# A change to a kernel

A Trainium2 kernel in raw Bass. Each change is traced through the code before it is run; then its result is given, and at the end why.

## The inputs

From the reference program:

~~~python
D_MODEL = 1024
BATCH = 1
SEQ = 512
DEPTH = 2
GRID_W = 64
CTX_LEN = 256
N_MIXERS = 2
N_FNET_LAYERS = (DEPTH + 1) // 2
N_RWKV_LAYERS = DEPTH // 2
N_VRES_LAYERS = N_RWKV_LAYERS - 1
FNET_GROUPS = 4
FNET_GROUP_DIM = D_MODEL // FNET_GROUPS
HEAD_SIZE = 64
N_HEADS = D_MODEL // HEAD_SIZE
D_DECAY_LORA = 64
D_AAA_LORA = 64
D_MV_LORA = 32
D_GATE_LORA = 128
N_DIRS = 2
N_EXPERTS = 16
D_EXPERT = 1024
CAPACITY_FACTOR = 2
NORM_EPS = 1e-6
LNX_EPS = 64e-5
HEAD_DIM = 64
N_GROUP_HEADS = 4
GROUP_WIDTH = N_GROUP_HEADS * HEAD_DIM
MIX_WIDTH = 4 * GROUP_WIDTH
MLA_Q_RANK = 256
MLA_KV_RANK = 128
MLA_NOPE = 64
MLA_ROPE = 32
MLA_V = 64
SWA_KV_HEADS = 2
SWA_WINDOW = 128
IDX_HEADS = 8
IDX_DIM = 32
DSA_TOPK = 256
FOX_HEADS = 4
D_FF = 4 * D_MODEL
ROPE_THETA = 10000.0
Q_BLOCK = 128
EPS = 1e-6
IN_WIDTH = sum(IN_SPLITS)
_drawn_inputs = setup_inputs
def setup_inputs(seed=0):
    out = dict(first_inputs(seed))
    for name, value in second_inputs(seed + 1).items():
        if name != "x":
            out[name + "_2"] = value
    return out
def setup_inputs(seed=0):
    import zlib
    import numpy as np
    out = dict(_drawn_inputs(seed))
    spreads = {}
    factors = {'ada_b': 3.033,
     'fnet_bo': 7.535,
     'rw_w1': 3.38,
     'rw_w2': 3.361,
     'rw_lnx_b': 8.0,
     'mla_q_norm_2': 8.0,
     'mla_kv_norm_2': 5.794,
     'swa_sinks_2': 8.0,
     'fox_b_f_2': 3.88}
    for name, (base, spread) in spreads.items():
        noise = np.random.default_rng([zlib.crc32(name.encode()), seed]).standard_normal(out[name].shape)
        drawn = base * np.exp(spread * noise) if base else spread * noise
        out[name] = __import__('jax').numpy.asarray(drawn.astype(out[name].dtype))
    for name, factor in factors.items():
        out[name] = (out[name] * factor).astype(out[name].dtype)
    return out
~~~

## The kernel

This version passes the check below. Parts that the changes do not touch are left out, as marked.

~~~python
import concourse.bass as bass
from concourse import mybir
from contextlib import ExitStack, contextmanager
import itertools
import math
import numpy as np
D = 1024
KT = D // 128
NX, NC = 512, 256
NE = 16
CAPX, CAPC = 2 * NX // NE, 2 * NC // NE
FILL = CAPX + CAPC
# ... lines 13 to 20 left out
HEADS = 4
# ... lines 22 to 27 left out
for _name, _w in [("c", 16), ("ada_b", 96), ("norm_g", 32), ("fnet_bo", 8), ("final_g", 8), ("mix", 48),
                  ("rwp", 81), ("router", 256), ("layer2", 54), ("final2", 8)]:
    VEC[_name] = (_n, _n + _w)
# ... lines 31 to 34 left out
for _name, _w in [("ident", 128), ("ones", 128), ("headones", 128), ("iota_row", CAPX), ("rows", 6),
                  ("chunk", 780), ("level", 12 * CH), ("strict", 2 * CH), ("incl", 2 * CH),
                   ("eye2", CH)]:
    TAB1[_name] = (_n, _n + _w)
# ... lines 39 to 42 left out
for _name, _w in [("cos64", 512), ("sin64", 512), ("cos32", 512), ("sin32", 512), ("rot64", 128), ("rot32", 128),
                  ("causal", 512), ("hide", 256), ("hidden", 512), ("upto", 512)]:
    TAB2[_name] = (_n, _n + _w)
# ... lines 46 to 49 left out
for _name, _w in [("C", 2 * 129), ("S", 2 * 128), ("cx", 2 * 257), ("cc", 129), ("sx", 2 * 255), ("sc", 127), ("alt", 386), ("w128", 1024)]:
    FN[_name] = (_n, _n + _w)
    _n += _w
assert _n <= 4096
PER = {
    "expert_ctx": dict(slab=12, fed=1),
    "expert": dict(slab=6, more=6, fed=1),
# ... lines 57 to 62 left out
for _d in range(2):
    _a = 1 - _d
    _zs = iter([("z", _a, _j) for _j in range(1, NCH)])
# ... lines 66 to 68 left out
    RK_PE += [("L", _d, _l, _g) for _l in range(LOOPED) for _g in range(2)]
# ... lines 70 to 75 left out
    _zs = iter([("z", _a, _j) for _j in range(1, NCH - 1)])
# ... lines 77 to 85 left out
    LV_DVE += [("T", _d, 0, _b) for _b in range(3)] + [("T", _d, _l, _g) for _l in range(1, LEVELS + 1) for _g in range(2)]
    LV_ACT += [("mv", _d, 2)] + [("HT", _d, _l, _g) for _l in range(1, LEVELS) for _g in range(2)]
    LV_POOL += [("ni", _d, _b) for _b in range(3)]
# ... lines 89 to 92 left out
for _name in RK_PE:
    _k, _rest = _name[0], _name[1:]
    if _k == "pre":
        RK_READ[_name] = {(1, 0)[_rest[1]]: [("act", (("pw", "pwc")[_rest[1]], _rest[0]))],
                          (5, 2)[_rest[1]]: [("act", (("pa", "pac")[_rest[1]], _rest[0]))]}
    elif _k == "z":
        RK_READ[_name] = {6: [("dve", _name)]} if _rest[1] < 11 else {}
        if _rest[1] == GC:
            RK_READ[_name][7] = [("dve", ("yf", _rest[0]))]
    elif _k == "kv":
        RK_READ[_name] = {(3, 0, 3)[_rest[1]]: [("dve", ("bc",) + _rest)]}
        if _rest[1]:
            RK_READ[_name][(None, 2, 4)[_rest[1]]] = [("dve", ("y",) + _rest)]
    elif _k in ("bc", "y"):
        RK_READ[_name] = {}
    elif _k == "sb":
        RK_READ[_name] = {_b: [("act", ("nt",) + _rest), ("act", ("ba",) + _rest)] for _b in (4, 5)}
    elif _k == "sk":
        RK_READ[_name] = {_b: [("dve", ("kt",) + _rest)] for _b in (0, 1)}
    elif _k == "L":
        _d, _l, _g = _rest
        RK_READ[_name] = {4 * _g + _b: [("lvd", ("T", _d, _l + 1, _g))] if _b < 2 else [("lva", ("HT", _d, _l + 1, _g))] for _b in range(4)}
    elif _k == "HT":
        RK_READ[_name] = {(2, 0)[_rest[2]] + _b: [("lvd", ("T", _rest[0], LEVELS, _rest[2]))] for _b in range(2)}
    else:
        _by = {"mean": ("dve", ("cen",)), "gate": ("dve", ("res",)), "x0": ("lvd", ("T", _rest[0], 0, _rest[-1]) if _k == "x0" else ())}
        _by.update({"mv": ("lva", _name)} if _rest[-1:] == (2,) else {})
        _by.update({_q: ("dve", _name) for _q in ("ar", "bonus")})
        RK_READ[_name] = {RK_BANK[_k][_rest[-1] if _rest else 0]: [_by.get(_k, ("act", _name))]}
RK_FREE, _last = {}, {}
for _before in (1, 0):
    for _name in RK_PE:
        RK_FREE[_name] = {_b: [(_e, _s, _was - _before) for _e, _s in _steps] for _b in RK_READ[_name] if _b in _last
                          for _was, _steps in [_last[_b]]}
        for _b, _steps in RK_READ[_name].items():
            _last[_b] = (_before, _steps)
def rk_count(order, p, name):
    return p * len(order) + (len(order) + place_in(order, name))
def lv_count(order, p, name):
    return p * len(order) + place_in(order, name) + LV_FIRST * (order is LV_ACT)
VARIANTS = ("mla", "swa", "fox", "dsa")
ATTENTION = [(_v, _i) for _v in VARIANTS for _i in range(NX // 128)]
AT_PE, AT_DVE, AT_ACT = [], [], []
def _index(i, half):
    return [("ix", i, h) for h in range(4 * half, 4 * half + 4)]
AT_PE += [("vtb", 0), ("vtb", 1), ("x", "cqi0"), ("x", "cqi1"), ("rot", "cqi0"), ("x", "cki"), ("rot", "cqi1"), ("x", "acq0"),
          ("rot", "cki"), ("x", "acq1")] + _index(1, 0) + [("x", "ackv")] + _index(1, 1) + [("x", "akr"), ("ss", 0), ("ss", 1)]
AT_PE += _index(2, 0) + [("x", "bk")] + _index(2, 1) + [("rot", "akr"), ("x", "bq0"), ("rot", "bk")] + _index(3, 0)
# ... lines 141 to 152 stand in the diff
AT_DVE += [("r", "qr0"), ("r", "qr1"), ("r", "bq1"), ("keep", 1), ("keep", 2), ("u", "cq0"), ("u", "cq1"), ("r", "cq0")]
AT_DVE += [("u", "ck0"), ("r", "cq1"), ("u", "ck1"), ("r", "ck0"), ("r", "ck1"), ("keep", 3)] + [("red", 0, _h) for _h in range(HEADS)]
# ... lines 155 to 170 stand in the diff
    if _name in (("uq", 2), ("uq", 3)):
        _by = ("dve", "u", TURNED[4 + _name[1]])
    if _k == "ss":
        _by = ("act", "root")
    AT_BANK[_name] = _b
    AT_FREE[_name] = [_read[_b]] if _b in _read else []
    _read[_b] = _by
class Steps:
    def __init__(self, order):
        self.order, self.last = order, 0
    def next(self, *name):
        at = place_in(self.order, name)
        n, self.last = at - self.last, at
        assert n > 0, name
        return n
    def one(self, *name):
        n = self.next(*name)
        assert n == 1, name
        return n
    def rest(self):
        n, self.last = len(self.order) - self.last, 0
        return n
class Tally:
    def __init__(self):
        self.n = 0
        self.loops = []
    def at(self, more=0):
        v = self.n + more
        for i, per in self.loops:
            v = i * per + v
        return v
EX_PE = {
    True: ["xs0", "xs1", "xsc", "putx", "putc", "g0", "u0", "g1", "T0", "u1", "T1", "d0", "d1",
           "sx0", "sx1", "sx2", "sx3", "sc0", "sx4", "sx5", "sx6", "sx7", "sc1"],
    False: ["xs0", "xs1", "putx", "g0", "u0", "g1", "T0", "u1", "T1", "d0", "d1"] + [f"sx{_f}" for _f in range(8)],
# ... lines 206 to 234 left out
class Side:
    def __init__(self, eng, K):
        self.eng, self.K = eng, K
        self.t = {k: Tally() for k in ("slab", "filled", "fed", "asked", "answered", "nd", "na", "np", "more")}
        self.bank, self.width = 0, 8
# ... lines 240 to 247 left out
        self.bank = 0
# ... lines 249 to 256 left out
    def source(self):
        return "more" if self.doubled and (self.t["slab"].n + self.t["more"].n) % (2 * RING) >= RING else "slab"
    def slot(self):
        name = self.source()
        return self.t[name].n % RING + (RING if name == "more" else 0)
# ... lines 262 to 272 left out
    def loop(self, name, turns):
        first = {k: t.n for k, t in self.t.items()}
        with self.eng.Fori(0, turns) as i:
            for k, t in self.t.items():
                t.loops.append((i, PER.get(name, {}).get(k, 0)))
            yield i
            for k, t in self.t.items():
                t.loops.pop()
                got = t.n - first[k]
                if got and got != PER.get(name, {}).get(k, 0):
                    self.K.wrong.add((name, k, got))
                if got:
                    t.n = first[k] + PER.get(name, {}).get(k, 0) * turns
def build(nc, slabs_d, vecs_d, tabs1_d, tabs2_d, aux_d, lora_d, x_d, ctx_d, out_d, kv_d):
    f32 = mybir.dt.float32
    ALU = mybir.AluOpType
    ACT = mybir.ActivationFunctionType
    AX = mybir.AxisListType.X
    stack = ExitStack()
    with stack:
        def sb(name, shape):
            return stack.enter_context(nc.sbuf_tensor(name, shape, f32))
        def sem(name):
            return stack.enter_context(nc.semaphore(name))
        ring = [sb(f"ring{s}", [128, KT, HALF]) for s in range(RING)]
        resx, resc = sb("resx", [128, KT, NX]), sb("resc", [128, KT, NC])
        hx, hc = sb("hx", [128, KT, NX]), sb("hc", [128, KT, NC])
        vecs, tabs1 = sb("vecs_sb", [128, NVEC]), sb("tabs1_sb", [128, NTAB1])
        mod = sb("mod", [128, 2, 6, KT, 2])
        mods = mod[:, :, :, :, :].rearrange("p l j k c -> p (l j k) c")
        cell = sb("cell", [1, 1])[:, :]
        tiny = sb("tiny", [128, 1])[:, :]
        work = sb("work", [128, WORK])
        PB = stack.enter_context(nc.psum_tensor("bank", [128, 8, 512], f32))
        P = [PB[:, i, :] for i in range(8)]
        slab_loaded = [sem(f"slab_loaded{s}") for s in range(2 * RING)]
        at_pe, at_dve, at_act, pe_steps, dve_steps = (sem(n) for n in ("at_pe", "at_dve", "at_act", "pe_steps", "dve_steps"))
        rk_pe, rk_dve, rk_act, rk_pool = (sem(n) for n in ("rk_pe", "rk_dve", "rk_act", "rk_pool"))
        kv_staged, kv_stored, k_loaded, v_loaded, g_loaded = (sem(n) for n in ("kv_staged", "kv_stored", "k_loaded", "v_loaded", "g_loaded"))
        ex_filled, ex_drained, ex_drained_act = (sem(n) for n in ("ex_filled", "ex_drained", "ex_drained_act"))
        norm_dve, norm_act, norm_pe, norm_pool = (sem(n) for n in ("norm_dve", "norm_act", "norm_pe", "norm_pool"))
        final_squared, gain_squared, final_added, final_summed = (sem(n) for n in ("final_squared", "gain_squared", "final_added", "final_summed"))
        squares_added, early_added = sem("squares_added"), sem("early_added")
        late_summed, late_copied, late_turned, late_placed, late_ready = (sem(n) for n in ("late_summed", "late_copied", "late_turned", "late_placed", "late_ready"))
        mix_filled, mix_drained = sem("mix_filled"), sem("mix_drained")
        ff_pe, ff_act, ff_drained, ff_made, ff_pool, ff_turned = (sem(n) for n in ("ff_pe", "ff_act", "ff_drained", "ff_made", "ff_pool", "ff_turned"))
        tok_filled, tok_drained, rows_stored = (sem(n) for n in ("tok_filled", "tok_drained", "rows_stored"))
        scattered, rows_back, act_steps = (sem(n) for n in ("scattered", "rows_back", "act_steps"))
        index_summed, index_ready, gathered, pool_steps = (sem(n) for n in ("index_summed", "index_ready", "gathered", "pool_steps"))
        slab_used, filled, drained, fed, mix_used = (sem(n) for n in ("slab_used", "filled", "drained", "fed", "mix_used"))
        asked, answered, tables_loaded, aux_loaded, stored = (sem(n) for n in ("asked", "answered", "tables_loaded", "aux_loaded", "stored"))
        class K:
            wrong = set()
            banks = P
        def vec(name):
            return vecs[:, VEC[name][0]:VEC[name][1]]
        def tab(name):
            return tabs1[:, TAB1[name][0]:TAB1[name][1]]
        def cut(whole, at, *shape):
            n = math.prod(shape)
            v = whole[:, at:at + n]
            if len(shape) == 2:
                v = v.rearrange("p (a b) -> p a b", a=shape[0])
            if len(shape) == 3:
                v = v.rearrange("p (a b c) -> p a b c", a=shape[0], b=shape[1])
            return v
# ... lines 339 to 500 left out
        S, o = cut(work, o, HEADS, NX), o + HEADS * NX
        PT, o = cut(work, o, HEADS, NX), o + HEADS * NX
# ... lines 503 to 540 left out
        cumk = rcf.rearrange("p (h n) -> p h n", h=HEADS)
        o = 1536
        aux = hcf[:, 0:o]
        pv, o = cut(hcf, o, 27), o + 32
        lf, o = cut(hcf, o, 4, HEADS), o + 16
        le, o = cut(hcf, o, 4, HEADS), o + 16
        sink, o = cut(hcf, o, HEADS), o + HEADS
        small, t8 = cut(hcf, o, 2), cut(hcf, o + 8, 8)
        o += 16
        lows, sums, esink = ([cut(hcf, o + at + HEADS * j, HEADS) for j in range(2)] for at in (0, 8, 16))
        rstd2, final_inv, final_root = (PT[:, j, :] for j in range(3))
        OT = hx
        VARIANTS_OUT = ("mla", "swa", "dsa", "fox")
        def span(v, i):
            return (128 * max(0, i - 1) if v == "swa" else 0), 128 * (i + 1)
        TURN = {"cqi0": (Fm, 10, 32, None), "cqi1": (Fm, 11, 32, None), "cki": (Fm, 17, 32, None), "akr": (Fm, 16, 32, None),
                "bk": (Fm, 5, 64, None), "bq0": (Fm, 3, 64, -64 ** -0.5), "bq1": (Fm, 4, 64, -64 ** -0.5),
                "qr0": (QR, 0, 32, -96 ** -0.5), "qr1": (QR, 1, 32, -96 ** -0.5), "cq0": (Fm, 6, 64, -64 ** -0.5),
                "cq1": (Fm, 7, 64, -64 ** -0.5), "ck0": (Fm, 8, 64, None), "ck1": (Fm, 9, 64, None)}
        PLAIN = {"acq0": 0, "acq1": 1, "ackv": 2, "dq0": 12, "dq1": 13, "dk0": 14, "dk1": 15}
        def rows_of(h):
            return slice(64 * (h % 2), 64 * (h % 2) + 64)
        def factors(v, h):
            return {"mla": [(QN[:, h // 2, :], KN[:, h // 2, :]), (QR[:, h // 2, :], Fm[:, 16, :])],
                    "swa": [(Fm[:, 3 + h // 2, :], Fm[:, 5, :])], "dsa": [(Fm[:, 6 + h // 2, :], Fm[:, 8 + h // 2, :])],
                    "fox": [(Fm[:, 12 + h // 2, :], Fm[:, 14 + h // 2, :])]}[v]
        def values(v, h):
            return {"mla": (VA, 64 * h), "swa": (VT, 64 * (h % 2)), "dsa": (VT, 128 + 64 * h), "fox": (VT, 384 + 64 * h)}[v]
        def at_done(engine, l, *name):
            order, count = {"pe": (AT_PE, at_pe), "dve": (AT_DVE, at_dve), "act": (AT_ACT, at_act)}[engine]
            return count, l * len(order) + place_in(order, name)
        def at_bank(*name):
            return P[AT_BANK[name]]
        CHAIN = [tuple(range(NCH)), (3, 2, 1, 0) + tuple(range(NCH - 1, 3, -1))]
        BATCHES = [slice(GC * b, GC * b + GC) for b in range(3)]
        def ex_count(order, l, i, name, first=0):
            per = {c: len(order[c]) if isinstance(order, dict) else len(order) for c in (True, False)}
            names = order[l == 0] if isinstance(order, dict) else order
            return i * per[l == 0] + (first + (NE // 2 * per[True] if l else 0) + place_in(names, name))
        def ex_pe(l, i, name):
            return ex_count(EX_PE, l, i, name)
        def ex_dve(l, i, name):
            return ex_count(EX_DVE, l, i, name, len(EX_DVE[True]))
        def ex_act(l, i, name):
            return ex_count(EX_ACT, l, i, name)
        def ex_bank(l, name):
            return P[EX_BANK[l == 0][name][0]]
        MIX = {"w": 1, "a": 4, "g": 5, "k": 2, "v": 3, "r": 0}
        LORA = [(0, NC, NX, "w"), (1, 0, NC, "w"), (2, NC, NX, "a"), (3, 0, NC, "a"), (4, NC, NX, "g")]
        WIDE = [(what, half) for what in "kvr" for half in range(2)]
        def wide(what, half):
            if what == "r":
                return [(((2, 3, 0, 1), (6, 7, 2, 3))[half][m4], m4, NC, NX) for m4 in range(4)]
            return [(2 * m4 + q, m4, at, n) for m4 in range(4) for q, (at, n) in enumerate(((NC, NX), (0, NC)))]
        DECAY = -math.exp(-0.5)
        CHUNKED = "p (c n) -> p c n"
        def rk_done(engine, p, *name):
            order = {"pe": RK_PE, "dve": RK_DVE, "act": RK_ACT, "pool": RK_POOL}[engine]
            return {"pe": rk_pe, "dve": rk_dve, "act": rk_act, "pool": rk_pool}[engine], rk_count(order, p, name)
        def lv_done(engine, p, *name):
            order = {"lvd": LV_DVE, "lva": LV_ACT, "lvp": LV_POOL}[engine]
            return {"lvd": lv_dve, "lva": lv_act, "lvp": lv_pool}[engine], lv_count(order, p, name)
        def rk_bank(*name):
# ... lines 604 to 608 left out
        def score_banks(name):
            b = {"sb": 4, "sk": 0}[name]
            return PB[:, b:b + 2, :].rearrange("p x n -> p (x n)")
        def factor_copies(name, kind):
            b, at = {"sb": 4, "sk": 0}[name], {"key": 128, "a": 384}[kind]
            return PB[:, b:b + 2, at:at + 128].rearrange("p x (c n) -> p x c n", c=2)
        PAIRED = "p (q i) n -> p q i n"
        def level_banks(kind, g):
            b = {"H": (0, 4), "HT": (2, 6), "last": (2, 0)}[kind][g]
            return PB[:, b:b + 2, 0:3 * CH].rearrange("p x (i n) -> p x i n", i=3)
# ... lines 619 to 711 left out
        def _(pe):
# ... lines 713 to 876 left out
            def moe(l, ctx):
# ... lines 878 to 948 left out
                def experts(i, by_dma=False):
# ... lines 950 to 984 left out
                    def turned(h):
                        bx = bank(f"T{h}x")
                        for q in range(4):
                            m = pe.transpose(bx[:, q * 128:(q + 1) * 128], hidx[:, q * 128:(q + 1) * 128], ident)
                        if ctx:
                            bcx = bank(f"T{h}c")
# ... lines 991 to 1124 left out
            def banks(p, *name, after=()):
# ... lines 1126 to 1128 left out
                for engine in ("dve", "act", "pool"):
                    order = {"dve": RK_DVE, "act": RK_ACT, "pool": RK_POOL}[engine]
                    last = max(((-step[1], place_in(order, step[2:])) for step in list(after) + freed if step[0] == engine), default=None)
                    if last:
                        pe.wait_ge(*rk_done(engine, p + last[0], *order[last[1] - 1]))
                for engine, order in (("lvd", LV_DVE), ("lva", LV_ACT), ("lvp", LV_POOL)):
                    last = max(((-step[1], place_in(order, step[2:])) for step in list(after) + freed if step[0] == engine), default=None)
# ... lines 1136 to 1141 left out
            def turned_inverse(p, d, b):
                out, = banks(p, "x0", d, b, after=[("lvp", 0, "ni", d, b)])
                other, = banks(p, "mv", d, b, after=[("act", 1, "vt", 1), ("dve", 1 - d, "mt", d, b)])
# ... lines 1145 to 1165 left out
            def key_sums(p, h):
                at, n = ((0, NC), (NC, NX))[h]
                out, = banks(p, "kn", h, after=[("act", 0, "kq"), *[("act", 0, "pac", 0)] * (p < 0)])
# ... lines 1169 to 1171 left out
            def head_sums(p, name, x, engine, step):
                out, = banks(p, name, after=[(engine, 0) + step])
                mm(out[:, :], headones, x, 0, 1).then_inc(rk_pe, rk.next(name))
            def gate_product(p):
                pe.wait_ge(g_loaded, p * 16 + 16)
                out, = banks(p, "gate", after=[("act", 0, "var")])
# ... lines 1178 to 1182 left out
            def looped_levels(p, d):
                ts, hs = lv_count(LV_DVE, p, ("T", d, 0, 0)), lv_count(LV_ACT, p, ("HT", d, 1, 0))
                banks(p, "L", d, 0, 0)
# ... lines 1186 to 1192 left out
                for l in range(LOOPED):
                    for g in range(2):
                        rk.one("L", d, l, g)
            def last_level(p, d, g):
                banks(p, "HT", d, LOOPED, g, after=[("lvd", 0, "T", d, LOOPED, g), ("lva", 0, "HT", d, LOOPED, g)])
                level_products(level_banks("last", g), TL, NT[d], g).then_inc(rk_pe, rk.one("HT", d, LOOPED, g))
            def chain(p, d, j):
                c = CHAIN[d][j]
                out = banks(p, "z", d, j, after=[("dve", d, "zi", d) if j == 1 else ("dve", 0, "z", d, j - 1)]
# ... lines 1202 to 1207 left out
            def scores(p, d, b, between=None):
                banks(p, "sb", d, b, after=[("pool", 0, "dec", d, b), ("dve", 0, "ara", d)])
# ... lines 1210 to 1232 left out
            def inverse_times(p, d, b):
                out, = banks(p, "wu", d, b, after=[("lvd", 0, "T", d, LEVELS, int(b > 0)), ("lva" if b == 2 else "act", 0, "mv", d, b)])
# ... lines 1235 to 1242 left out
            def chunk_products(p, d, b, beside=None):
                out, = banks(p, "ar", d, b, after=[("act", 0, "wu", d, b)] + [("pool", 0, "qm", d, b)] * (b > 0))
# ... lines 1245 to 1363 left out
            kept_warm(P[0], 1)
            gate_product(KT)
            kept_warm(P[0], 1)
            pe.wait_ge(*rk_done("dve", KT, "res"))
            me.first_bank()
            me.width = 7
            dense_summed([(Rx[:, 1:KT + 1, :], NX)], [(sqx3, P[7], NX)], 2)
            me.width = 8
            moe(1, False)
            for n, k in enumerate((0, 2, 4, 6, 7)):
                if k < 6:
                    pe.wait_ge(final_added, n + 1)
                else:
                    pe.wait_ge(final_squared, k + 1)
                m = mm(P[0][:, :], ones, sq2[:, k, :], n, 5)
            m.then_inc(norm_pe, me.add("np"))
            for n, k in enumerate((0, 2, 4, 6)):
                pe.wait_ge(final_added, n + 4)
                m = mm(P[7][:, :], ones, sq_gain[:, k, :], n, 4)
            m.then_inc(final_summed, 1)
            kept_warm(P[1], 2)
            me.t["np"].n += 1
            me.t["na"].n += 2 * KT + 1
            me.t["nd"].n += 2 * KT
            def at_ready(l, *name, after=()):
                for engine, order in (("dve", AT_DVE), ("act", AT_ACT)):
                    last = max((place_in(order, step[1:]) for step in list(after) + AT_FREE.get(name, []) if step[0] == engine), default=0)
                    if last:
                        pe.wait_ge(*at_done(engine, l, *order[last - 1]))
                pe.sem_inc(pe_steps)
                return P[AT_BANK[name]] if name in AT_BANK else None
            def at_slab():
                pe.wait_ge(slab_loaded[me.slot()], me.landed())
                return me.next_slab()
            with me.loop("layer", 2) as l:
                ak = Steps(AT_PE)
                def product(name, w, c0):
                    out = at_ready(l, "x", name)
                    for k in range(KT):
                        m = mm(out[:, :], w[:, k, c0:c0 + 128], hx[:, k, :], k, KT)
                    m.then_inc(at_pe, ak.one("x", name))
                def by_token(out, w, c0, n, tt):
                    for k in range(KT):
                        m = mm(out, hx[:, k, tt * 128:(tt + 1) * 128], w[:, k, c0:c0 + n], k, KT)
                    return m
                def rotated(name):
                    out = at_ready(l, "rot", name, after=[("dve", "u", name)])
                    mm(out[:, :], tab2(f"rot{TURN[name][2]}"), sines[TURNED.index(name) % 3], 0, 1).then_inc(at_pe, ak.one("rot", name))
                def index_scores(i, half):
                    n = 128 * (i + 1)
                    for h in range(4 * half, 4 * half + 4):
                        out = at_ready(l, "ix", i, h, after=[("dve", "r", "cki")])
                        rows = slice(32 * (h % 4), 32 * (h % 4) + 32)
                        mm(out[:, 0:n], Fm[rows, 10 + h // 4, 128 * i:128 * i + 128], Fm[rows, 17, 0:n], 0, 1).then_inc(at_pe, ak.one("ix", i, h))
                def low_rank(j):
                    out = at_ready(l, "uq", j, after=[("dve", "nrm")])
                    if j < 4:
                        for k in range(2):
                            m = mm(out[:, :], uq[:, k, j * 128:(j + 1) * 128], Fm[:, k, :], k, 2)
                    else:
                        m = mm(out[:, :], ukv[:, (j - 4) * 128:(j - 3) * 128], Fm[:, 2, :], 0, 1)
                    m.then_inc(at_pe, ak.one("uq", j))
                def forgets(h):
                    out = at_ready(l, "fg", h, after=[("dve", "lf", 2)])
# ... lines 1428 to 1430 left out
                def logits(u, pair):
                    v, i = ATTENTION[u]
                    k0, k1 = span(v, i)
                    n = k1 - k0
                    outs = [at_ready(l, "L", u, h) for h in pair]
                    parts = len(factors(v, 0))
                    for part in range(parts):
                        for out, h in zip(outs, pair):
                            q, key = factors(v, h)[part]
                            m = pe.matmul(out[:, 0:n], q[rows_of(h), 128 * i:128 * i + 128], key[rows_of(h), k0:k1], start=(part == 0), stop=(part == parts - 1 and v != "fox"))
                            if part == parts - 1 and v != "fox":
                                m.then_inc(at_pe, ak.one("L", u, h))
                    if v == "fox":
                        for out, h in zip(outs, pair):
                            pe.matmul(out[:, n - 128:n], ident, tab2("hidden")[:, 384:512], start=False, stop=True).then_inc(at_pe, ak.one("L", u, h))
                def turned(u, h):
                    v, i = ATTENTION[u]
                    k0, k1 = span(v, i)
                    out = at_ready(l, "T", u, h, after=[("act", "exp", u, h)])
                    for a in range(0, k1 - k0, 128):
                        m = pe.transpose(out[:, a:a + 128], S[:, h, a:a + 128], ident)
                    m.then_inc(at_pe, ak.one("T", u, h))
                def times_values(u, pair):
# ... lines 1454 to 1456 left out
                    out = at_ready(l, "A", u, after=[("act", "pt", u, h) for h in pair])
# ... lines 1458 to 1464 left out
                def roots_spread(u):
                    out = at_ready(l, "R", u, after=[("dve", "rs", u)])
                    for h in range(HEADS):
                        m = mm(head_place(out, h), sums[u % 2][:, h:h + 1].to_broadcast([128, 64]), ident, 0, 1)
                    m.then_inc(at_pe, ak.one("R", u))
# ... lines 1470 to 1476 left out
                for j in range(2):
                    out = at_ready(l, "vtb", j)
# ... lines 1479 to 1496 left out
                product("akr", w, 0)
                for j, tiles in enumerate(((0, 1), (2,))):
                    out = at_ready(l, "ss", j, after=[("act", "x", "ackv")])
# ... lines 1500 to 1505 left out
                rotated("akr")
# ... lines 1507 to 1510 left out
                uq = aux[:, 0:1024].rearrange("p (k n) -> p k n", k=2)
# ... lines 1512 to 1514 left out
                for j in range(2):
                    out = at_ready(l, "va", j)
# ... lines 1517 to 1520 left out
                product("bq1", w, 384)
                pe.drain().then_inc(slab_used, 1)
                index_scores(3, 1)
                rotated("qr0")
                w = at_slab()
                for tt in range(4):
                    out = at_ready(l, "vta", tt)
                    by_token(out[:, :], w, 0, 512, tt).then_inc(at_pe, ak.one("vta", tt))
                    if tt == 0:
                        rotated("qr1")
                        rotated("bq1")
                    elif tt == 1:
                        forgets(0)
                        forgets(1)
                    elif tt == 2:
                        forgets(2)
                        forgets(3)
                pe.drain().then_inc(slab_used, 1)
                w = at_slab()
                product("cq0", w, 0)
                product("cq1", w, 128)
                rotated("cq0")
                product("ck0", w, 256)
                rotated("cq1")
                product("ck1", w, 384)
                pe.drain().then_inc(slab_used, 1)
                rotated("ck0")
                w = at_slab()
# ... lines 1549 to 1571 stand in the diff
                pe.wait_ge(*at_done("dve", l, "ev", len(ATTENTION) - 1))
                me.first_bank()
                me.width = 7
                dense_summed([(OT, NX)], [(sq2, P[7], NX)], l * 2 + 3)
                me.width = 8
                me.t["na"].n += 1
                me.t["nd"].n += 2 * KT
                pe.wait_ge(drained, me.first_bank())
                def block_of(n, a, sums, b, ready=None, turned=None, made=None, last=True):
                    def term(name, left, right, each=None):
                        count = left.shape[1]
                        for k in range(count):
                            if each:
                                each(k)
                            m = mm(ff_result(n, name), left[:, k, :], right[:, k, :], k, count)
                            if name == "p3" and k == 0 and last:
                                m.then_inc(slab_used, 1)
                        return m
                    def summed(step):
                        pe.wait_ge(ff_pool, l * (4 * FF) + (4 * n + step))
                        if turned:
                            pe.wait_ge(ff_turned, l * 4 + step)
                    if n >= 2:
                        pe.wait_ge(ff_drained, l * FF + (n - 1))
                    term("p1", a["a11"], b["b11"], ready and ready(0))
                    term("p2", a["a12"], b["b21"], ready and ready(1))
                    summed(1)
                    if made is not None:
# ... lines 1600 to 1634 left out
        def _(act):
# ... lines 1636 to 1684 left out
            def moe(l, ctx):
# ... lines 1686 to 1707 left out
                def experts(i, by_dma=False):
# ... lines 1709 to 1714 left out
                    def turned(h):
                        act.wait_ge(ex_filled, ex_pe(l, i, f"T{h}"))
                        if ctx:
# ... lines 1718 to 1724 left out
                            act.activation(hidTc[:, 4 * h:4 * h + 4, :].rearrange("p (a c) n -> p c a n", a=2),
                                           ex_bank(l, f"T{h}c")[:, 0:256].rearrange("p (c a n) -> p c a n", c=2, a=2), ACT.Copy)
                        act.activation(hidTx[:, 4 * h:4 * h + 4, :], ex_bank(l, f"T{h}x")[:, :].rearrange("p (q n) -> p q n", q=4),
# ... lines 1728 to 1765 left out
            def copied(p, dst, src, *name, scale=1.0):
                act.wait_ge(*rk_done("pe", p, *({"nt": "sb", "ba": "sb"}.get(name[0], name[0]),) + name[1:]))
# ... lines 1768 to 1834 left out
            def level_copies(p, d, l):
                for g in range(2):
                    act.wait_ge(*rk_done("pe", p, "L", d, l - 1, g))
# ... lines 1838 to 1946 left out
            with me.loop("layer", 2) as l:
# ... lines 1948 to 1951 left out
                ak = Steps(AT_ACT)
# ... lines 1953 to 1970 left out
                def exponentials(u, pair):
                    v, i = ATTENTION[u]
                    n = span(v, i)[1] - span(v, i)[0]
                    for h in pair:
                        low = lows[u % 2][:, h:h + 1]
                        act.wait_ge(*at_done("dve", l, "red", u, h))
                        if v == "swa":
                            act.activation(esink[u % 2][:, h:h + 1], pv[:, 19 + h:20 + h], ACT.Exp, bias=low)
                        act.activation(S[:, h, 0:n], at_bank("L", u, h)[:, 0:n], ACT.Exp, bias=low, scale=-1.0, accum_out=sums[u % 2][:, h:h + 1])
                        act.drain().then_inc(at_act, ak.one("exp", u, h))
                def weights_back(u, h):
# ... lines 1982 to 1984 left out
                    act.wait_ge(*at_done("pe", l, "T", u, h))
                    act.activation(copied_to, at_bank("T", u, h)[:, 0:n], ACT.Copy).then_inc(at_act, ak.one("pt", u, h))
                def roots_back(u):
                    act.wait_ge(*at_done("pe", l, "R", u))
                    if u > 0:
                        act.wait_ge(*at_done("dve", l, "ev", u - 1))
                    act.activation(spread, at_bank("R", u)[:, 0:256], ACT.Copy).then_inc(at_act, ak.one("rb", u))
# ... lines 1992 to 1996 left out
                act.wait_ge(*at_done("dve", l, "lf", 1))
                act.activation(le, le, ACT.Ln).then_inc(at_act, ak.one("lfl"))
                squared("acq1")
                relu_of(1, 0)
                squared("ackv")
                relu_of(1, 1)
                act.wait_ge(*at_done("pe", l, "ss", 1))
                act.activation(S[:, 0, :], at_bank("ss", 0)[:, :], ACT.Ln, bias=small[:, 0:1], scale=1.0 / 256)
                act.activation(S[:, 1, :], at_bank("ss", 1)[:, :], ACT.Ln, bias=small[:, 0:1], scale=1.0 / 128)
                act.drain()
                act.activation(S[:, 0:2, :], S[:, 0:2, :], ACT.Exp, scale=-0.5).then_inc(at_act, ak.one("root"))
                relu_of(2, 0)
                relu_of(2, 1)
                relu_of(3, 0)
                for j in range(2):
                    copied(QN[:, j, :], at_bank("uq", j)[:, :], "uq", j, scale=-96 ** -0.5)
                for j in range(2):
                    copied(KN[:, j, :], at_bank("uq", 4 + j)[:, :], "uq", 4 + j)
                for j in range(2):
                    token_rows(VA, "va", j, 256)
                relu_of(3, 1)
                for tt in range(2):
                    copied(VT[:, tt, 0:512], at_bank("vta", tt)[:, :], "vta", tt)
                copied(cumk[:, 0, :], at_bank("fg", 0)[:, :], "fg", 0)
                copied(cumk[:, 1, :], at_bank("fg", 1)[:, :], "fg", 1)
                copied(VT[:, 2, 0:512], at_bank("vta", 2)[:, :], "vta", 2)
                copied(cumk[:, 2, :], at_bank("fg", 2)[:, :], "fg", 2)
# ... lines 2024 to 2040 stand in the diff
                me.t["nd"].n += KT
                for n in range(FF):
                    if n > FF - 4:
                        for k in (2 * (n - FF + 3), 2 * (n - FF + 3) + 1):
                            tile_square(k, [(resx, hx)])
                    act.wait_ge(ff_pe, l * FF + (n + 1))
                    if n:
                        act.wait_ge(ff_drained, l * FF + n)
                    act.activation(keep1, ff_result(n, "p1"), ACT.Copy).then_inc(ff_act, 1)
                    act.activation(keep4, ff_result(n, "p4"), ACT.Copy).then_inc(ff_act, 1)
                for k in (KT - 2, KT - 1):
                    tile_square(k, [(resx, hx)])
            root(rstd2, [(P[7], NX)])
            for k in range(KT):
                act.wait_ge(norm_dve, me.next("nd"))
                act.dma_start(out_d[128 * k:128 * k + 128, :], hx[:, k, :]).then_inc(stored, 16)
            act.wait_ge(stored, 16 * KT)
        @block.vector
        def _(v):
            me = Side(v, K)
            t = me.t
            def pass_on():
                v.memset(cell, 0.0)
            def tt(out, a, b, op):
                v.tensor_tensor(out, a, b, op)
            def ts(out, a, s1, op0, s2=None, op1=None):
                if op1 is None:
# ... lines 2068 to 2368 left out
            def step_of(p, d, l, g):
                v.wait_ge(*rk_done("pe", p, "L", d, l - 1, g))
# ... lines 2371 to 2588 left out
            with me.loop("layer", 2) as l:
# ... lines 2590 to 2599 left out
                def joined(name):
                    dst, j, d, scale = TURN[name]
                    v.wait_ge(*at_done("pe", l, "rot", name))
                    v.tensor_tensor(dst[:, j, :], dst[:, j, :], at_bank("rot", name)[:, :], ALU.add).then_inc(at_dve, ak.one("r", name))
# ... lines 2604 to 2621 left out
                def lowest(u, h):
# ... lines 2623 to 2625 left out
                    v.wait_ge(*at_done("pe", l, "L", u, h))
# ... lines 2627 to 2635 left out
                    bank = at_bank("L", u, h)[:, 0:n]
# ... lines 2637 to 2642 left out
                def roots_of(u):
                    v.wait_ge(*at_done("act", l, "exp", u, HEADS - 1))
# ... lines 2645 to 2648 left out
                def rows_out(u):
                    va, i = ATTENTION[u]
                    j = 2 * VARIANTS_OUT.index(va)
                    v.wait_ge(*at_done("pe", l, "A", u))
                    v.wait_ge(*at_done("act", l, "rb", u))
                    v.tensor_tensor(OT[:, j:j + 2, 128 * i:128 * i + 128], at_bank("A", u)[:, 0:256].rearrange("p (a n) -> p a n", a=2),
# ... lines 2655 to 2681 left out
                taken("akr", ("x", "akr"))
# ... lines 2683 to 2686 left out
                joined("akr")
# ... lines 2688 to 2694 left out
                taken("qr0", ("uq", 2))
                taken("qr1", ("uq", 3))
# ... lines 2697 to 2702 left out
                joined("qr1")
# ... lines 2704 to 2717 left out
                taken("ck1", ("x", "ck1"))
                joined("ck0")
                rounds(3, 3)
                joined("ck1")
                rounds(3, 3)
                hidden(3)
                for h in range(HEADS):
                    lowest(0, h)
                for u in range(len(ATTENTION)):
                    roots_of(u)
                    for h in range(HEADS):
# ... lines 2729 to 2978 left out
def shape_tables():
# ... lines 2980 to 3001 left out
    for d in (64, 32):
# ... lines 3003 to 3006 left out
        rot = np.zeros((128, 128))
        for r in range(128):
            if r % d < half:
                rot[r + half, r] = -1.0
            else:
                rot[r - half, r] = 1.0
        t2[f"rot{d}"] = rot
# ... lines 3014 to 3031 left out
    for name, T, at in (("x", 512, 0), ("c", 256, 257)):
        half = T // 2
        r = 1.0 / math.sqrt(T * 256)
        weight = np.where(np.arange(half) == 0, r, 2 * r)[:, None]
        put("c" + name, np.cos(angles(np.arange(half), np.arange(half + 1), T)) * weight, half + 1)
        put("s" + name, -np.sin(angles(np.arange(1, half), np.arange(1, half), T)) * 2 * r, half - 1)
        first[int(name == "c"), FN["alt"][0] + at:FN["alt"][0] + at + half + 1] = r * (-1.0) ** np.arange(half + 1)
    return pack(t1, TAB1), pack(t2, TAB2), first.astype(f)
def lay_out(i):
# ... lines 3041 to 3091 left out
    (acq, ackv, akr, bq, bk, bv, cq, ck, cv, cqi, cki, cw, dq, dk, dv, df) = cols
    swap = np.concatenate([np.arange(64 * h, 64 * h + 64) for h in (0, 2, 1, 3)])
    order = np.concatenate([dv[128:], cw, df, cqi, np.zeros(116, int), np.tile(cki, 4), acq, ackv, np.tile(akr, 4), bk, bq[swap],
# ... lines 3095 to 3117 left out
    def tiles(v):
        return v.reshape(-1, 128).T
# ... lines 3120 to 3134 left out
    return {"slabs": slabs, "vecs": vecs, "tabs1": tabs1, "tabs2": tabs2, "aux": aux, "lora": lora,
            "xT": np.ascontiguousarray(g["x"][0].T), "ctxT": np.ascontiguousarray(g["ctx"][0].T)}
def kernel(**inputs):
# ... lines 3138 to 3148 left out
    return _np.ascontiguousarray(r.results[0]["outT"].T)[None]
~~~

## The check

Each version is built for the chip and then run in the instruction-level simulator with its race detector on. The run must end, and the outputs must be finite and agree with the reference within bounds. A version can fail by a data race, a semaphore race, a deadlock, NaN or inf, wrong values, a read of memory that it has not written, or a refusal by the build. The simulator fills memory that was never written with NaN and refuses most reads of bytes that still belong to an earlier tile.

## Change 1, to the kernel above

~~~diff
--- before.py
+++ after.py
@@ -141,12 +141,11 @@
 AT_PE += [("uq", _j) for _j in range(6)] + [("va", 0), ("va", 1), ("rot", "bq0"), ("x", "bq1")] + _index(3, 1) + [("rot", "qr0")]
 AT_PE += [("vta", 0), ("rot", "qr1"), ("rot", "bq1"), ("vta", 1), ("fg", 0), ("fg", 1), ("vta", 2), ("fg", 2), ("fg", 3), ("vta", 3)]
 AT_PE += [("x", "cq0"), ("x", "cq1"), ("rot", "cq0"), ("x", "ck0"), ("rot", "cq1"), ("x", "ck1"), ("rot", "ck0"), ("x", "dq0"),
-          ("rot", "ck1"), ("x", "dq1"), ("x", "dk0"), ("x", "dk1")]
-AT_PE += [("L", 0, _h) for _h in range(HEADS)]
+          ("rot", "ck1"), ("x", "dq1")] + [("L", 0, _h) for _h in range(HEADS)] + [("x", "dk0"), ("x", "dk1")]
 AT_ACT += [("vtb", 0), ("vtb", 1), ("lfe",), ("x", "acq0"), ("lfl",), ("x", "acq1")] + _index(1, 0) + [("x", "ackv")] + _index(1, 1)
 AT_ACT += [("root",)] + _index(2, 0) + _index(2, 1) + _index(3, 0) + [("uq", 0), ("uq", 1), ("uq", 4), ("uq", 5), ("va", 0), ("va", 1)]
 AT_ACT += _index(3, 1) + [("vta", 0), ("vta", 1), ("fg", 0), ("fg", 1), ("vta", 2), ("fg", 2), ("fg", 3), ("vta", 3)]
-AT_ACT += [("x", "dq0"), ("x", "dq1"), ("x", "dk0"), ("x", "dk1")] + [("exp", 0, _h) for _h in range(HEADS)]
+AT_ACT += [("x", "dq0"), ("x", "dq1")] + [("exp", 0, _h) for _h in range(HEADS)] + [("x", "dk0"), ("x", "dk1")]
 AT_DVE += [("u", "cqi0"), ("u", "cqi1"), ("lf", 0), ("r", "cqi0"), ("u", "cki"), ("r", "cqi1"), ("lf", 1), ("r", "cki"), ("lf", 2)]
 AT_DVE += _index(1, 0) + _index(1, 1) + [("u", "akr")] + _index(2, 0) + [("u", "bk")] + _index(2, 1) + [("r", "akr"), ("nrm",)]
 AT_DVE += [("u", "bq0"), ("r", "bk")] + _index(3, 0) + [("u", "qr0"), ("u", "qr1"), ("r", "bq0"), ("u", "bq1")] + _index(3, 1)
@@ -155,16 +154,16 @@
 for _u in range(len(ATTENTION)):
     _more = _u + 1 < len(ATTENTION)
     AT_PE += [("T", _u, 0), ("T", _u, 1)] + [("L", _u + 1, 0), ("L", _u + 1, 1)] * _more
-    AT_PE += [("T", _u, 2), ("T", _u, 3)] + [("L", _u + 1, 2), ("L", _u + 1, 3)] * _more + [("R", _u), ("A", _u)]
-    AT_ACT += [("pt", _u, _h) for _h in range(HEADS)] + [("exp", _u + 1, 0), ("exp", _u + 1, 1)] * _more + [("rb", _u)]
-    AT_ACT += [("exp", _u + 1, 2), ("exp", _u + 1, 3)] * _more
+    AT_PE += [("T", _u, 2), ("T", _u, 3), ("R", _u)] + [("L", _u + 1, 2), ("L", _u + 1, 3)] * _more + [("A", _u)]
+    AT_ACT += [("pt", _u, _h) for _h in range(HEADS)] + [("rb", _u)]
+    AT_ACT += [("exp", _u + 1, _h) for _h in range(HEADS)] * _more
     AT_DVE += [("rs", _u)] + [("red", _u + 1, _h) for _h in range(HEADS)] * _more + [("ev", _u)]
 TURNED = ["cqi0", "cqi1", "cki", "akr", "bk", "bq0", "qr0", "qr1", "bq1", "cq0", "cq1", "ck0", "ck1"]
 AT_BANK, AT_FREE = {}, {}
 _read = {}
 for _j, _name in enumerate(AT_PE):
     _k = _name[0]
-    _b = {"L": _name[-1], "T": 4 + _name[-1] % 2 if _k == "T" else 0, "A": 6, "R": 7}.get(_k, _j % 8)
+    _b = {"L": _name[-1], "T": (4, 5, 7)[(HEADS * _name[1] + _name[-1]) % 3] if _k == "T" else 0, "A": 6, "R": 6}.get(_k, _j % 8)
     _by = {"L": ("act", "exp"), "T": ("act", "pt"), "A": ("dve", "ev"), "R": ("act", "rb"), "rot": ("dve", "r")}.get(_k, ("act", _k)) + _name[1:]
     if _k == "x" and _name[1] in TURNED:
         _by = ("dve", "u") + _name[1:]
@@ -1549,23 +1548,25 @@
                 product("dq0", w, 0)
                 rotated("ck1")
                 product("dq1", w, 128)
+                at_ready(l, after=[("act", "uq", 5), ("dve", "r", "qr1"), ("dve", "r", "akr")])
+                logits(0, (0, 1))
+                logits(0, (2, 3))
                 product("dk0", w, 256)
                 product("dk1", w, 384)
                 pe.drain().then_inc(slab_used, 1)
-                at_ready(l, after=[("act", "x", "dk1"), ("dve", "r", "ck1")])
-                logits(0, (0, 1))
-                logits(0, (2, 3))
                 for u in range(len(ATTENTION)):
                     more = u + 1 < len(ATTENTION)
+                    if u == 3:
+                        at_ready(l, after=[("act", "x", "dk1"), ("dve", "r", "ck1")])
                     turned(u, 0)
                     turned(u, 1)
                     if more:
                         logits(u + 1, (0, 1))
                     turned(u, 2)
                     turned(u, 3)
+                    roots_spread(u)
                     if more:
                         logits(u + 1, (2, 3))
-                    roots_spread(u)
                     times_values(u, (0, 1))
                     times_values(u, (2, 3)).then_inc(at_pe, ak.one("A", u))
                 assert ak.rest() == 0
@@ -2024,17 +2025,16 @@
                 copied(cumk[:, 3, :], at_bank("fg", 3)[:, :], "fg", 3)
                 copied(VT[:, 3, 0:512], at_bank("vta", 3)[:, :], "vta", 3)
                 for name, scale in (("dq0", -64 ** -0.5), ("dq1", -64 ** -0.5), ("dk0", 1.0), ("dk1", 1.0)):
+                    if name == "dk0":
+                        exponentials(0, range(HEADS))
                     copied(Fm[:, PLAIN[name], :], at_bank("x", name)[:, :], "x", name, scale=scale)
-                exponentials(0, range(HEADS))
                 for u in range(len(ATTENTION)):
                     more = u + 1 < len(ATTENTION)
                     for h in range(HEADS):
                         weights_back(u, h)
-                    if more:
-                        exponentials(u + 1, (0, 1))
                     roots_back(u)
                     if more:
-                        exponentials(u + 1, (2, 3))
+                        exponentials(u + 1, range(HEADS))
                 assert ak.rest() == 0
                 tile_squares([(resx, sq2)])
                 root(rstd3, [(P[7], NX)])
~~~

### Trace

1. The diff, in order.
   - AT_PE: ("L",0,0..3) now stands before ("x","dk0") and ("x","dk1"). Their indices, and so their `_j % 8` banks, change.
   - AT_ACT: ("exp",0,h) now stands before the dk0 and dk1 copies.
   - Per-unit lists: ("R",u) moves ahead of ("L",u+1,2..3). ("rb",u) moves ahead of all of ("exp",u+1,h).
   - Bank map: T rotates over banks 4, 5, 7. R moves from bank 7 to bank 6, which A uses.
   - PE body: an early `at_ready` names uq 5, r qr1 and r akr. The old one, naming dk1 and ck1, moves to `u == 3`. `roots_spread` moves.
   - ACT body: `exponentials` moves in two places.

2. Do emitted steps match the lists, given that `one` asserts a step of exactly 1?
   - PE emits dq0, rot ck1, dq1, L0 0..3, dk0, dk1. It then emits T0 T1 L0' L1' T2 T3 R L2' L3' A per unit, which is the list.
   - ACT emits dq0, dq1, exp 0..3, then dk0 and dk1. Each unit emits pt 0..3, rb, exp u+1 0..3. The last unit (u=15) ends with rb.
   - AT_DVE is unchanged.
   - The final `ak.rest() == 0` holds on both changed engines.

3. Banks before the attention loop. Counting AT_PE from 0 gives ss1 at 21, index(3,0) at 34–37, uq 38–43, bq1 47, vta0 53, vta3 62 and cq0 63. Next come cq1 64 (bank 0), rot cq0 65 (1), ck0 66 (2), rot cq1 67 (3), ck1 68 (4), rot ck0 69 (5), dq0 70 (6), rot ck1 71 (7) and dq1 72 (0). L 0 0..3 are 73–76, pinned to banks 0..3. dk0 is 77 (bank 5) and dk1 is 78 (bank 6).
   - L00 waits on act x dq1, L01 on r cq0, L02 on u ck0, L03 on r cq1.
   - dk0 waits on r ck0, dk1 on act x dq0.
   - T(0,0) in bank 4 waits on u ck1. T(0,1) in bank 5 waits on act x dk0. T(0,2) in bank 7 waits on r ck1. T(0,3) in bank 4 waits on pt(0,0). R 0 in bank 6 waits on act x dk1.

   AT_FREE is computed from the same list and `at_ready` turns each entry into a wait. The reused banks are all covered.

4. Can L 0 read operands not yet written? ATTENTION begins ("mla",0). Its factors are QN, KN, QR and Fm[16].
   - QN comes from uq 0,1 and KN from uq 4,5, copied by ACT in that order. The uq 5 wait covers both.
   - QR comes from r qr0 then r qr1, and Fm[16] from r akr. The DVE maximum is r qr1, after both others.
   - With an empty name, `AT_FREE.get((), [])` is empty and the function returns None, so the call is legal.

   Units 1 to 3 are also mla. The first other variant is unit 4 (swa), whose logits are emitted inside u=3, after the moved `at_ready` on dk1 and r ck1. r ck1 follows r bk, r bq1 and all cq/ck joins. dk1 follows dq and dk0 on ACT, so dsa and fox operands are covered as well.

5. Does the earlier exp 0 overwrite S while something still uses it? exp(0,h) waits on red(0,h). DVE reaches red only after r ck1 and keep 3, and red waits on L(0,h). PE issues that after rot ck1, so even scratch held near S by DVE or PE would be finished. ACT's root use is covered through DVE, which waits for `root` before `nrm`, ahead of red 0, on which exp 0 waits. The dk0/dk1 copies now following exp write Fm[14] and Fm[15], not S.

6. `OT = hx`: could ev 0 overwrite hx while dk0/dk1 still read it? ev(0) waits on A 0, which PE issues after both products. The Trainium skill's TensorE page says matmuls start and complete in program order, so the A count implies the dk reads are done. The slab release stays after dk1.

7. Bank 6 is now shared by R and A.
   - R u writes after its maximum DVE wait, rs u. AT_DVE runs rs u, red u+1, ev u, so rs u comes after ev u-1, the reader of A u-1.
   - A u has AT_FREE act rb u. Both halves of `times_values` call `at_ready("A", u)`, whose maximum over pt and rb is rb u, so ACT has copied R out before A's first matmul.
   - rb u writes `spread` after its ev u-1 wait, and ev u waits on rb u.

   The `head_place` lines are left out, but R is evacuated before A's matmuls begin, so clearing has_written bits in that bank loses no live sum. A's own accumulation pattern is not touched. Both the collision and accumulation suspicions end at the rb wait.

8. T rotation. Unit 0 uses banks 4, 5, 7, 4; unit 1 uses 5, 7, 4, 5; unit 7 (28..31) uses 5, 7, 4, 5; unit 15 (60..63) uses 4, 5, 7, 4. Each reuse waits on the pt three transposes earlier: T(0,3) on pt(0,0), T(1,0) on pt(0,1). L keeps 0..3 and A/R keep 6, so no bank overlaps. After the loop PE waits for ev 15, itself after rb 15 and every pt, before `dense_summed` takes P[7].

9. Is there a cycle among the engines?
   - Start: ACT stops at exp 0 for red 0. DVE needs keep 3, whose index work and ACT relu precede it. PE has issued L 0 without needing dk0. PE's dk0 waits only on r ck0 and dk1 on dq0. ACT then copies dk0 and dk1, and T(0,0) proceeds.
   - Unit u: T needs exp u, already emitted. T(u,3) needs pt(u,0), which needs only T(u,0). R u needs rs u, which needs exp(u,3) and ev u-1; that needs A u-1 and rb u-1.
   - rb u needs R u, which no longer stands behind L(u+1,2..3). exp u+1 needs red u+1, which needs L(u+1,h), whose bank needs exp(u,h). A u needs rb u, not exp u+1.
   - DVE has red u+1 before ev u. L(u+1,2..3) precede A u on PE and need nothing from ev u.

   The graph has no back edge.

10. Double-buffered small tiles and PT. exp u+2 rewrites sums[u%2] after red u+2, following L(u+2), which PE issues after R u has read those sums. lows[u%2] is rewritten by red u+2 after rs u+1 waited on exp u+1. esink follows the same path. pt(u+1,h) overwrites PT after T(u+1,h), behind A u in PE order. exp u+1 overwrites S only after pt u on ACT, which waited for every T u. Fox's `lowest` lines are left out, but DVE has by then waited on exp of earlier units, later on ACT than the fg copies.

11. `pe_steps` receives one extra increment per layer from the added `at_ready`. No printed line waits on that semaphore, and its other uses are left out, so this is a small residual. The at_pe, at_act and at_dve list lengths are unchanged, so the per-layer `l * len(order)` offsets hold.

12. The riskiest new access is R u and A u sharing bank 6 with DVE's read of A u-1. It is closed by rs u standing after ev u-1 and by AT_FREE adding rb u to A. The early logits are closed by the uq 5 and r qr1 waits plus the `u == 3` gate. The forecast is a pass.

Verdict before the run: it passes the check (chance of passing: 91 in 100).

### Result

The version passed the check.

## Why change 1 passed

A near version failed with a data race:

~~~text
PsumBankConflict: PSUM bank conflict (core 0): Activation READ(bank) and the earlier PE WRITE(bank) both use PSUM bank 6, partitions 0-31, and nothing orders them: the earlier instruction is PE instruction #15106 and engine Activation is only synchronized with PE instructions through #15103.
Prior Instruction I-12675 :  PE Matmult out=[dt.float32@bank_set+3200:[[4096, 64], [1, 128]]] in=[dt.float32@work_set+23088:[[25344, 128], [1, 128]], dt.float32@work_set+19120:[[25344, 128], [1, 64]]] start_tensor_calc=True stop_tensor_calc=True tile_size=(128, 64) tile_position=(0, 0) 
[cut]
~~~

From that version to this one (the hunks that bear on the fault; 4 others are left out):

~~~diff
--- before.py
+++ after.py
@@ -164,5 +164,5 @@
 for _j, _name in enumerate(AT_PE):
     _k = _name[0]
-    _b = {"L": _name[-1], "T": (4, 5, 7)[(HEADS * _name[1] + _name[-1]) % 3] if _k == "T" else 0, "A": 6, "R": 8}.get(_k, _j % 8)
+    _b = {"L": _name[-1], "T": (4, 5, 7)[(HEADS * _name[1] + _name[-1]) % 3] if _k == "T" else 0, "A": 6, "R": 6}.get(_k, _j % 8)
     _by = {"L": ("act", "exp"), "T": ("act", "pt"), "A": ("dve", "ev"), "R": ("act", "rb"), "rot": ("dve", "r")}.get(_k, ("act", _k)) + _name[1:]
     if _k == "x" and _name[1] in TURNED:
@@ -307,5 +305,4 @@
         PB = stack.enter_context(nc.psum_tensor("bank", [128, 8, 512], f32))
         P = [PB[:, i, :] for i in range(8)]
-        AT_PLACE = P + [PB[:, 6, 256:512]]
         slab_loaded = [sem(f"slab_loaded{s}") for s in range(2 * RING)]
         at_pe, at_dve, at_act, pe_steps, dve_steps = (sem(n) for n in ("at_pe", "at_dve", "at_act", "pe_steps", "dve_steps"))
@@ -573,5 +570,5 @@
             return count, l * len(order) + place_in(order, name)
         def at_bank(*name):
-            return AT_PLACE[AT_BANK[name]]
+            return P[AT_BANK[name]]
         CHAIN = [tuple(range(NCH)), (3, 2, 1, 0) + tuple(range(NCH - 1, 3, -1))]
         BATCHES = [slice(GC * b, GC * b + GC) for b in range(3)]
@@ -1394,5 +1391,5 @@
                         pe.wait_ge(*at_done(engine, l, *order[last - 1]))
                 pe.sem_inc(pe_steps)
-                return AT_PLACE[AT_BANK[name]] if name in AT_BANK else None
+                return P[AT_BANK[name]] if name in AT_BANK else None
             def at_slab():
                 pe.wait_ge(slab_loaded[me.slot()], me.landed())
~~~

The weakest place is bank 6, which now takes both `R` and `A`: ACT must finish reading `R` u before PE writes `A` u. The line that keeps it right is `"A": 6, "R": 6` with `AT_FREE[_name] = [_read[_b]]`. `R` u leaves `("act", "rb", u)` in `_read[6]`, so `A` u waits for it through `at_ready`. `rb` u follows every `pt` u in `AT_ACT`, so it is the step waited for.

The near version gave `R` the key 8, placed at `PB[:, 6, 256:512]`. The physical bank was the same, the key was not. `A` u then found `ev` u-1 in `_read[6]` (for u = 0, a step from before the attention loop), and nothing made it wait for `rb` u. The message fits: an Activation read of bank 6 against a PE write at element 3200, which is bank 6 (3072) plus column 128, inside the columns `A` uses. Likely the pair is `roots_back` and `times_values`; the message does not name the reader's line. Disjoint columns did not help. The deciding rule, that two engines on one bank and quadrant need an order, stands in the message and in the Trainium skill's PSUM page, which says the chip raises an error there.

The other direction holds: `rs` u follows `ev` u-1 in `AT_DVE`, and `R` u waits for it. The moved `R` and `exp` order is not what closes the race.

The trace in hindsight. The forecast was right. Step 7 decided it: it found that `A` u waits for `rb` u through `AT_FREE`, and that `R` u waits for `rs` u, which follows `ev` u-1. The first of these is the ordering whose absence the near run reported. The recount agrees: `dk0` is 77 in bank 5, `dk1` is 78 in bank 6, and units 1, 7 and 15 take banks 5 7 4 5, 5 7 4 5 and 4 5 7 4. Steps 7, 10 and 11 touch left-out lines: `head_place`, the fox part of `lowest`, and other uses of `pe_steps`. The pass settles those doubts for the simulator; the chip was not run.

To carry over. When two products are put into one PSUM bank, check that the table of last readers is keyed by the physical bank: a separate key for half a bank drops the wait between one engine's read and the TensorE write, even at disjoint columns.
